# A change to a kernel

A Trainium2 kernel in Tile. Each change is traced through the code before it is run; then its result is given, and at the end why.

## The inputs

From the reference program:

~~~python
D_MODEL = 1024
BATCH = 1
SEQ = 1024
DEPTH = 1
CTX_LEN = 256
GRID_W = 64
HG_HEADS = 4
HG_DK = 128
HG_DV = 128
HG_WIDTH = HG_HEADS * HG_DK
HG_CHUNK = 64
RG_WIDTH = 512
RG_BLOCKS = 8
RG_BLOCK = RG_WIDTH // RG_BLOCKS
RG_CONV = 4
RG_C = 8.0
MIX_WIDTH = HG_WIDTH + RG_WIDTH
IN_COLS = 5 * HG_WIDTH + 2 * RG_WIDTH
D_FF = -(-8 * D_MODEL // (3 * 256)) * 256
N_MOD = 6
EPS = 1e-6
kernel_name = 'hybrid_hgrn2_rglru_prefix_dit_block'
_drawn_inputs = setup_inputs
def setup_inputs(seed: int = 0) -> dict:
    key = jax.random.key(seed)
    ks = jax.random.split(key, 24)
    def nrm(k, shape, scale):
        return scale * jax.random.normal(k, shape, jnp.float32)
    a0 = jax.random.uniform(ks[16], (DEPTH, 2, RG_WIDTH), jnp.float32, 0.9, 0.999)
    s = a0 ** (1.0 / RG_C)
    return {
        'x': nrm(ks[0], (BATCH, SEQ, D_MODEL), 1.0),
        'c': nrm(ks[1], (BATCH, D_MODEL), 1.0),
        'ctx': nrm(ks[2], (BATCH, CTX_LEN, D_MODEL), 1.0),
        'c_ctx': nrm(ks[3], (D_MODEL,), 1.0),
        'w_mod': nrm(ks[4], (DEPTH, D_MODEL, N_MOD * D_MODEL), 0.5 * D_MODEL ** -0.5),
        'b_mod': nrm(ks[5], (DEPTH, N_MOD * D_MODEL), 0.02),
        'norm_g': 1.0 + nrm(ks[6], (DEPTH, 4, D_MODEL), 0.02),
        'w_in': nrm(ks[7], (DEPTH, D_MODEL, IN_COLS), D_MODEL ** -0.5),
        'hg_lb_logits': nrm(ks[8], (DEPTH, 2, HG_WIDTH), 1.0),
        'hg_gnorm': 1.0 + nrm(ks[9], (DEPTH, HG_DV), 0.02),
        'rg_conv_w': nrm(ks[10], (DEPTH, RG_CONV, RG_WIDTH), RG_CONV ** -0.5),
        'rg_conv_b': nrm(ks[11], (DEPTH, RG_WIDTH), 0.02),
        'rg_w_a': nrm(ks[12], (DEPTH, 2, RG_BLOCKS, RG_BLOCK, RG_BLOCK), RG_BLOCK ** -0.5),
        'rg_b_a': nrm(ks[13], (DEPTH, 2, RG_WIDTH), 0.02),
        'rg_w_x': nrm(ks[14], (DEPTH, 2, RG_BLOCKS, RG_BLOCK, RG_BLOCK), RG_BLOCK ** -0.5),
        'rg_b_x': nrm(ks[15], (DEPTH, 2, RG_WIDTH), 0.02),
        'rg_lambda': jnp.log(s) - jnp.log1p(-s),
        'w_out': nrm(ks[17], (DEPTH, MIX_WIDTH, D_MODEL), MIX_WIDTH ** -0.5),
        'w_ffn_gate': nrm(ks[18], (DEPTH, D_MODEL, D_FF), D_MODEL ** -0.5),
        'w_ffn_up': nrm(ks[19], (DEPTH, D_MODEL, D_FF), D_MODEL ** -0.5),
        'w_ffn_down': nrm(ks[20], (DEPTH, D_FF, D_MODEL), D_FF ** -0.5),
    }
def setup_inputs(seed=0):
    import zlib
    import numpy as np
    out = dict(_drawn_inputs(seed))
    spreads = {}
    factors = {'ctx': 3.455,
     'norm_g': 4.122,
     'hg_gnorm': 76.477,
     'rg_b_a': 105.462,
     'rg_b_x': 92.507,
     'rg_conv_b': 8.404,
     'c_ctx': 3.589}
    for name, (base, spread) in spreads.items():
        noise = np.random.default_rng([zlib.crc32(name.encode()), seed]).standard_normal(out[name].shape)
        drawn = base * np.exp(spread * noise) if base else spread * noise
        out[name] = jnp.asarray(drawn.astype(out[name].dtype))
    for name, factor in factors.items():
        out[name] = (out[name] * factor).astype(out[name].dtype)
    return out
~~~

## The kernel

This version passes the check below. Parts that the changes do not touch are left out, as marked.

~~~python
from contextlib import ExitStack
import numpy as np
import concourse.bass as bass
import concourse.tile as tile
from concourse import mybir
from concourse._compat import with_exitstack
F32 = mybir.dt.float32
F32R = mybir.dt.float32r
U8 = mybir.dt.uint8
AF = mybir.ActivationFunctionType
ALU = mybir.AluOpType
PSUM = bass.MemoryType.PSUM
DRAM = bass.MemoryType.DRAM
P = 128
D = 1024
KD = D // P
SEQ = 1024
CTX = 256
T = SEQ + CTX
HW_ = 512
NH = 4
FF = 2816
KF = FF // P
EPS = 1e-6
NR = 77
LEVELS = (1, 2, 4, 8, 16, 32)
def level_masks():
    s = np.arange(P)[:, None]
    t = np.arange(P)[None, :]
    out = [s == t]
    for m in LEVELS:
        out.append((s // (2 * m) == t // (2 * m)) & (s // m != t // m))
    return np.concatenate([x.astype(np.float32) for x in out], axis=1)
def view(base, off, dims):
    return bass.AP(base.tensor, base.offset + off, [base.ap[0], *dims])
@with_exitstack
def block_kernel(ctx: ExitStack, tc: tile.TileContext, x, c, cx, c_ctx, w_mod, b_mod, norm_g, w_in, lb_logits, gnorm,
                 conv_w, conv_b, w_a, b_a, w_x, b_x, lam, w_out, w_g, w_u, w_d, identity, masks, out):
    nc = tc.nc
    V, S, G, PE, SP = nc.vector, nc.scalar, nc.gpsimd, nc.tensor, nc.sync
    const = ctx.enter_context(tc.tile_pool(name="const", bufs=1))
    dram = ctx.enter_context(tc.tile_pool(name="dram", bufs=1, space=DRAM))
    psm = ctx.enter_context(tc.tile_pool(name="psm", bufs=4, space=PSUM))
    psx = ctx.enter_context(tc.tile_pool(name="psx", bufs=4, space=PSUM))
    sm = ctx.enter_context(tc.tile_pool(name="sm", bufs=4))
    def ps_mm():
        return psm.tile([P, 512], F32, tag="mm", name="mm")
    def ps_x():
        return psx.tile([P, 512], F32, tag="px", name="px")
    OMG = ((0, 4), (4, 7), (7, 8))
    om_d = [[dram.tile([e - a, P, 512], F32, name=f"om_d{a}{b}") for b in range(2)] for a, e in OMG]
    g_d = [[dram.tile([P, 512], F32, name=f"g_d{n}_{j}") for j in range(KF // 2)] for n in range(7)]
    mod_d = [dram.tile([1, D], F32, name=f"mod_d{j}") for j in range(4)]
    x1_d = [dram.tile([P, D], F32, name=f"x1_d{i}") for i in range(8)]
    ident = const.tile([P, P], F32, name="ident")
    SP.dma_start(ident, identity)
    rowc = const.tile([16, P], F32, name="rowc")
    SP.dma_start(rowc[0:8], c)
    SP.dma_start(rowc[8:16], c_ctx)
    rows = const.tile([NR, P], F32, name="rows")
    r0 = 0
    offs, small = {}, []
    for name, src, n in (("lb", lb_logits, 8), ("cw", conv_w, 16), ("cb", conv_b, 4), ("ba", b_a, 8), ("bx", b_x, 8), ("lam", lam, 8),
                         ("gn", gnorm, 1), ("bm", b_mod[0:16], 16), ("g0", norm_g[0:8], 8)):
        small.append((rows[r0:r0 + n], src))
        offs[name] = r0
        r0 += n
    mask = const.tile([P, 7, P], U8, name="mask")
    neg_half = const.tile([P, 8], F32, name="neg_half")
    V.memset(neg_half, -0.5)
    ones = const.tile([P, 1], F32, name="ones")
    V.memset(ones, 1.0)
    zeros = const.tile([P, CTX], F32, name="zeros")
    V.memset(zeros, 0.0)
    pt = ps_x()
    PE.transpose(pt[:, :16], rowc, ident[:16, :16])
    cc = const.tile([P, 16], F32, name="cc")
    cs = const.tile([P, 16], F32, name="cs")
    V.tensor_copy(cc, pt[:, :16])
    S.activation(cs, pt[:, :16], AF.Sigmoid)
    c2 = const.tile([P, KD, 2], F32, name="c2")
    V.tensor_mul(c2, cs.rearrange("p (v k) -> p k v", v=2), cc.rearrange("p (v k) -> p k v", v=2))
    cols = const.tile([P, NR], F32, name="cols")
    def col(name, j, n=1):
        return cols[:, offs[name] + j:offs[name] + j + n]
    def view1(ap, j):
        return ap[8 * j:8 * j + 8].rearrange("(o a) p -> o (a p)", o=1)
    def rstd_from(sumsq, n, width):
        ms = sm.tile([P, 4], F32, tag="ms", name="ms")
        V.tensor_scalar(ms[:, :width], sumsq, 1.0 / n, EPS, op0=ALU.mult, op1=ALU.add)
        rs = sm.tile([P, 4], F32, tag="rs", name="rs")
        G.tensor_tensor(rs[:, :width], ms[:, :width], neg_half[:, :width], op=ALU.pow)
        return rs
    def split(hi, lo, src):
        S.activation(hi, src, AF.Copy)
        V.tensor_sub(lo, src, hi.bitcast(F32))
    def mm3(ps, lh, ll, rh, rl, first, last):
        PE.matmul(ps, lh, rh, start=first, stop=False)
        PE.matmul(ps, lh, rl, start=False, stop=False)
        PE.matmul(ps, ll, rh, start=False, stop=last)
    def pool(name, side="left"):
        return tc.tile_pool(name=name, bufs=1, side=side, reuse_waits="tile")
    ph1 = ExitStack()
    hpool = ph1.enter_context(pool("hpool"))
    wpool = ph1.enter_context(pool("wpool"))
    BL = ((0, 512), (512, 512), (1024, 256))
    hh = [hpool.tile([P, KD, n], F32R, name=f"hh{b}") for b, (_, n) in enumerate(BL)]
    hl = [hpool.tile([P, KD, n], F32R, name=f"hl{b}") for b, (_, n) in enumerate(BL)]
    prepped = {}
    def prep_w(c0):
        raw = wpool.tile([P, KD, P], F32, tag="raw", name="raw", bufs=2)
        SP.dma_start(raw, w_in[:, c0:c0 + P].rearrange("(k p) f -> p k f", p=P))
        hi = wpool.tile([P, KD, P], F32R, tag="whi", name="whi", bufs=2)
        lo = wpool.tile([P, KD, P], F32R, tag="wlo", name="wlo", bufs=2)
        split(hi, lo, raw)
        prepped[c0] = hi, lo
    def inproj(c0, blocks, evac):
        if c0 not in prepped:
            prep_w(c0)
        hi, lo = prepped.pop(c0)
        for b in blocks:
            n = BL[b][1]
            ps = ps_mm()
            for k in range(KD):
                mm3(ps[:, :n], hi[:, k, :], lo[:, k, :], hh[b][:, k, :], hl[b][:, k, :], k == 0, k == KD - 1)
            evac(b, ps[:, :n])
    with pool("st") as st:
        xt = {}
        def load_x(b):
            for i in range(4 * b, 4 * b + (4 if b < 2 else 2)):
                xt[i] = st.tile([P, D], F32, tag="xt", name="xt", bufs=8)
                SP.dma_start(xt[i], x[i * P:(i + 1) * P, :] if i < 8 else cx[(i - 8) * P:(i - 7) * P, :])
        def norm_x(b):
            for i in range(4 * b, 4 * b + (4 if b < 2 else 2)):
                ss = sm.tile([P, 1], F32, tag="ss", name="ss")
                jk = st.tile([P, D], F32, tag="jk", name="jk")
                S.activation(jk, xt[i], AF.Square, accum_out=ss)
                rs = rstd_from(ss, D, 1)
                V.tensor_scalar_mul(xt[i], xt[i], rs[:, 0:1])
        def turn(b, k):
            pt = ps_x()
            n = BL[b][1]
            for i in range(n // P):
                PE.transpose(pt[:, i * P:(i + 1) * P], xt[4 * b + i][:, k * P:(k + 1) * P], ident)
            return pt[:, :n]
        pm = [ps_mm() for _ in range(4)]
        wms = []
        def load_wm(k):
            wms.append(st.tile([P, 2 * D], F32, tag="wm", name="wm", bufs=3))
            SP.dma_start(wms[k], w_mod[k * P:(k + 1) * P, 0:2 * D])
        with tc.manual_schedule(engines={nc.sync.engine}):
            for k in range(2):
                load_wm(k)
# ... lines 154 to 163 left out
            mk = st.tile([P, 7 * P], F32, name="mk")
            SP.dma_start(mk, masks)
        for k in range(KD):
            for n in range(4):
                PE.matmul(pm[n][:2, :], c2[:, k, :], wms[k][:, n * 512:(n + 1) * 512], start=(k == 0), stop=(k == KD - 1))
        norm_x(0)
        xa = st.tile([P, KD, 512], F32, name="xa")
        for k in range(KD):
            S.activation(xa[:, k, :], turn(0, k), AF.Copy)
        pt = ps_x()
        PE.transpose(pt[:, :NR], rows, ident[:NR, :NR])
        V.tensor_copy(cols, pt[:, :NR])
        la = const.tile([P, 8], F32, name="la")
        lg = const.tile([P, 8], F32, name="lg")
        ls = const.tile([P, 8], F32, name="ls")
        ls2 = const.tile([P, 8], F32, name="ls2")
        lp = const.tile([P, 8], F32, name="lp")
        S.activation(la, col("lam", 0, 8), AF.Abs)
        S.activation(lg, la, AF.Sigmoid, scale=-1.0)
# ... lines 183 to 189 left out
        V.scalar_tensor_tensor(lp, lp, 1.0, ls, op0=ALU.add, op1=ALU.mult)
        V.tensor_scalar_min(la, col("lam", 0, 8), 0.0)
        V.scalar_tensor_tensor(la, lp, -2.0, la, op0=ALU.mult, op1=ALU.add)
        loga = const.tile([P, 8], F32, name="loga")
        nloga = const.tile([P, 8], F32, name="nloga")
        V.tensor_scalar_mul(loga, la, 8.0)
        V.tensor_scalar_mul(nloga, la, -8.0)
        lbe = const.tile([P, 8], F32, name="lbe")
        lbr = const.tile([P, 8], F32, name="lbr")
        lb = const.tile([P, 8], F32, name="lb")
        omlb = const.tile([P, 8], F32, name="omlb")
# ... lines 201 to 203 left out
        V.tensor_mul(lbe, lbe, lbr)
        V.tensor_sub(lb, lbe, lbe)
        V.tensor_scalar(omlb, lb, -1.0, 1.0, op0=ALU.mult, op1=ALU.add)
        mrow = st.tile([2, 2 * D], F32, name="mrow")
        for n in range(4):
            if n % 2:
                V.tensor_copy(mrow[:, n * 512:(n + 1) * 512], pm[n][:2, :])
            else:
                S.activation(mrow[:, n * 512:(n + 1) * 512], pm[n][:2, :], AF.Copy)
        pt = ps_x()
        for j in range(16):
            PE.transpose(pt[:, 2 * j:2 * j + 2], mrow[:, j * P:(j + 1) * P], ident[0:2, 0:2])
        mcol = st.tile([P, 16, 2], F32, name="mcol")
        V.tensor_add(mcol, pt[:, 0:32].rearrange("p (j v) -> p j v", v=2), col("bm", 0, 16).unsqueeze(2).to_broadcast([P, 16, 2]))
        V.scalar_tensor_tensor(mcol[:, 8:16, :], mcol[:, 8:16, :], 1.0, col("g0", 0, 8).unsqueeze(2).to_broadcast([P, 8, 2]),
                               op0=ALU.add, op1=ALU.mult)
        for b in range(3):
            n = BL[b][1]
# ... lines 222 to 224 left out
            for k in range(KD):
                src = turn(b, k) if b else xa[:, k, :]
                hf = st.tile([P, 512], F32, tag="hf", name="hf", bufs=3)
                S.activation(hh[b][:, k, :], src, AF.Identity, bias=mcol[:, k, v:v + 1], scale=mcol[:, 8 + k, v:v + 1])
                V.tensor_scalar(hf[:, :n], src, mcol[:, 8 + k, v:v + 1], mcol[:, k, v:v + 1], op0=ALU.mult, op1=ALU.add)
                V.tensor_sub(hl[b][:, k, :], hf[:, :n], hh[b][:, k, :].bitcast(F32))
        V.tensor_copy(mask.rearrange("p a b -> p (a b)"), mk)
    cur = [None]
    def slot(tag, shape, bufs):
        return cur[0].tile(shape, F32, tag=tag, name=tag, bufs=bufs)
    def mod_rows():
        for j in range(4):
            for n in range(2):
                acc = slot("acc", [P, 512], 1)
                c0 = (2 + j) * D + n * 512
                for k in range(KD):
                    rw = slot("on", [P, 4, P], 2).rearrange("p a b -> p (a b)")
                    SP.dma_start(rw, w_mod[k * P:(k + 1) * P, c0:c0 + 512])
                    if k == 0:
                        V.tensor_scalar_mul(acc, rw, c2[:, k, 0:1])
                    else:
                        V.scalar_tensor_tensor(acc, rw, c2[:, k, 0:1], acc, op0=ALU.mult, op1=ALU.add)
                    yield
                ps = ps_x()
                PE.matmul(ps[0:1, :], ones, acc, start=True, stop=True)
                br, gr = (slot("kt", [P, 4, P], 2).rearrange("p a b -> p (a b)") for _ in range(2))
                SP.dma_start(br[0:1, :], view1(b_mod, 2 + j)[:, n * 512:(n + 1) * 512])
                V.tensor_add(br[0:1, :], br[0:1, :], ps[0:1, :])
                if j != 1:
                    SP.dma_start(gr[0:1, :], view1(norm_g, {0: 1, 2: 2, 3: 3}[j])[:, n * 512:(n + 1) * 512])
                    V.scalar_tensor_tensor(br[0:1, :], br[0:1, :], 1.0 if j == 2 else 0.0, gr[0:1, :], op0=ALU.add, op1=ALU.mult)
                SP.dma_start(mod_d[j][:, n * 512:(n + 1) * 512], br[0:1, :])
    steps = mod_rows()
    def mod_steps(h, n=2):
        for _ in range(n):
            next(steps, None)
    def rg_gates():
        bd = slot("bd", [P, 4, 4, P], 1)
        G.memset(bd, 0.0)
        for d in range(2):
            for w, src in ((0, w_a), (1, w_x)):
                for e in range(2):
                    SP.dma_start(bd[e * 64:(e + 1) * 64, :, 2 * d + w, e * 64:(e + 1) * 64],
                                 src[d].rearrange("(t e) i j -> e i t j", e=2)[e])
        return bd
    def rg_unit(t, bd):
        ul = slot("ul", [P, 16, 67], 1)
        uc = slot("uc", [P, 259], 1)
# ... lines 273 to 276 left out
        def ev_u(b, ps):
            if b < 2:
                S.activation(ul[:, 8 * b:8 * b + 8, 2:66], ps.rearrange("p (r w) -> p r w", w=64), AF.Copy)
            else:
                S.activation(uc[:, 2:258], ps, AF.Copy)
        inproj(5 * HW_ + t * P, (0, 1, 2), ev_u)
        v = slot("v", [P, T], 2)
        vl = v[:, 0:SEQ].rearrange("p (r w) -> p r w", w=64)
        S.activation(vl, ul[:, :, 0:64], AF.Identity, bias=col("cb", t), scale=col("cw", t))
        S.activation(v[:, SEQ:], uc[:, 0:CTX], AF.Identity, bias=col("cb", t), scale=col("cw", t))
        for j in range(1, 4):
            V.scalar_tensor_tensor(vl, ul[:, :, j:j + 64], col("cw", 4 * j + t), vl, op0=ALU.mult, op1=ALU.add)
            V.scalar_tensor_tensor(v[:, SEQ:], uc[:, j:j + CTX], col("cw", 4 * j + t), v[:, SEQ:], op0=ALU.mult, op1=ALU.add)
        gg = slot("gg", [P, SEQ], 2)
        def ev_g(b, ps):
            gx = slot("gx", [P, 512], 1)
            t2 = slot("t2", [P, 512], 1)
            S.activation(gx, ps, AF.Copy)
            S.activation(t2, gx, AF.Square, scale=0.044715 ** 0.5)
            V.scalar_tensor_tensor(t2, t2, 1.0, gx, op0=ALU.add, op1=ALU.mult)
            S.activation(t2, t2, AF.Sigmoid, scale=2.0 * (2.0 / np.pi) ** 0.5)
            V.tensor_mul(gg[:, b * 512:(b + 1) * 512], gx, t2)
        inproj(5 * HW_ + 512 + t * P, (0, 1), ev_g)
        rr, xx, tt = [], [], []
        for d in range(2):
            r = slot("r", [P, T], 2)
# ... lines 303 to 313 left out
            xx.append(ii)
            tt.append(th)
        for d in range(2):
            j = 4 * d + t
            S.activation(rr[d], rr[d], AF.Exp, scale=loga[:, j:j + 1])
            a2 = slot("a2", [P, T], 1)
            S.activation(a2, rr[d], AF.Square)
            V.scalar_tensor_tensor(tt[d], a2, 1.0, tt[d], op0=ALU.add, op1=ALU.mult)
        hs = []
        for d in range(2):
# ... lines 324 to 326 left out
            def fl(a, o, n):
                return view(a, o + n - 1, [(-1, n)]) if d else a[:, o:o + n]
# ... lines 329 to 336 left out
    def hg_unit(h):
        q = slot("q", [P, SEQ], 1)
        f = slot("f", [P, 2, T], 1)
        ww = [slot("ww", [P, 2, 512, 2], 2) for _ in range(2)]
        kc = slot("kc", [P, 2, CTX], 1)
        def ev_q(b, ps):
            s = slot("tmp", [P, 512], 2)
            S.activation(s, ps, AF.Sigmoid)
            V.tensor_mul(q[:, b * 512:(b + 1) * 512], s, ps)
            mod_steps(h)
        inproj(h * P, (0, 1), ev_q)
        for d in range(2):
            j = d * NH + h
            def ev_z(b, ps):
                o, n = BL[b]
                fv = f[:, d, o:o + n]
                kv = ww[b][:, 1, :, d] if b < 2 else kc[:, d, :]
                S.activation(fv, ps, AF.Sigmoid)
                S.activation(kv, ps, AF.Sigmoid, scale=-1.0)
                S.activation(fv, fv, AF.Identity, bias=lb[:, j:j + 1], scale=omlb[:, j:j + 1])
                S.activation(kv, kv, AF.Copy, scale=omlb[:, j:j + 1])
                mod_steps(h)
            inproj((1 + d) * HW_ + h * P, (0, 1, 2), ev_z)
        vt = slot("vt", [P, 10, P], 1)
        def ev_v(b, ps):
            n = BL[b][1]
            tmp = slot("tmp", [P, 512], 2)
            S.activation(tmp[:, :n], ps, AF.Copy)
            pv = ps_x()
            for i in range(n // P):
                PE.transpose(pv[:, i * P:(i + 1) * P], tmp[:, i * P:(i + 1) * P], ident)
            S.activation(vt[:, 4 * b:4 * b + n // P, :].rearrange("p a b -> p (a b)"), pv[:, :n], AF.Copy)
        inproj(3 * HW_ + h * P, (0, 1, 2), ev_v)
        s_t = [slot("st", [P, 8, P], 2) for _ in range(2)]
        for d in range(2):
            fc = f[:, d, SEQ:]
            pr = slot("pr", [P, CTX], 1)
            if d == 0:
                V.tensor_tensor_scan(view(pr, CTX - 1, [(-1, CTX)]), view(fc, CTX - 1, [(-1, CTX)]), zeros[:, :CTX],
                                     initial=1.0, op0=ALU.mult, op1=ALU.add)
                V.tensor_mul(kc[:, 0, 0:CTX - 1], kc[:, 0, 0:CTX - 1], pr[:, 1:CTX])
            else:
                V.tensor_tensor_scan(pr, fc, zeros[:, :CTX], initial=1.0, op0=ALU.mult, op1=ALU.add)
                V.tensor_mul(kc[:, 1, 1:CTX], kc[:, 1, 1:CTX], pr[:, 0:CTX - 1])
        pk = ps_x()
        for d in range(2):
            for i in range(2):
# ... lines 384 to 392 left out
        at = [slot("at", [P, 4, P], 2) for _ in range(2)]
# ... lines 394 to 433 left out
        for b, d in ((0, 0), (1, 1), (1, 0), (0, 1)):
# ... lines 435 to 445 left out
            for cc in cs_:
                i = cc % 4
                nx = cc + 1 if d == 0 else cc - 1
                V.scalar_tensor_tensor(s_t[d][:, nx, :], s_t[d][:, cc, :], tot[b][0][:, d, i:i + 1], pu[:, i * P:(i + 1) * P],
                                       op0=ALU.mult, op1=ALU.add)
        for b in range(2):
            po = ps_x()
            for i in range(4):
                cc = 4 * b + i
# ... lines 455 to 458 left out
            ss = sm.tile([P, 4], F32, tag="ss4", name="ss4")
            jk = slot("jk", [P, P], 1)
            for i in range(4):
                S.activation(jk, po[:, i * P:(i + 1) * P], AF.Square, accum_out=ss[:, i:i + 1])
            rs = rstd_from(ss, P, 4)
            on = slot("on", [P, 4, P], 2)
            V.tensor_mul(on, po.rearrange("p (c t) -> p c t", c=4), rs.unsqueeze(2).to_broadcast([P, 4, P]))
            pt = ps_x()
            for i in range(4):
                PE.transpose(pt[:, i * P:(i + 1) * P], on[:, i, :], ident)
            S.activation(og[h][:, b * 512:(b + 1) * 512], pt, AF.Copy, scale=col("gn", 0))
    ogp = ph1.enter_context(pool("ogp"))
    og = [ogp.tile([P, SEQ], F32, name=f"og{h}") for h in range(NH)]
    with pool("hgp", "right") as cur[0]:
        for h in range(NH):
            hg_unit(h)
# ... lines 475 to 482 left out
    woh = [wop.tile([P, D], F32R, name=f"woh{k}") for k in range(KD)]
    wol = [wop.tile([P, D], F32R, name=f"wol{k}") for k in range(KD)]
    for h in range(NH):
        def ev_gt(b, ps):
            s = ogp.tile([P, 512], F32, tag="sg", name="sg", bufs=2)
            S.activation(s, ps, AF.Sigmoid)
            V.tensor_mul(s, s, ps)
            V.tensor_mul(s, s, og[h][:, b * 512:(b + 1) * 512])
            SP.dma_start(om_d[1][b][h] if h < 3 else om_d[2][b][0], s)
        inproj(4 * HW_ + h * P, (0, 1), ev_gt)
    for k in range(KD):
        r = (k + NH) % KD * P
        raw = wpool.tile([P, KD, P], F32, tag="raw", name="raw", bufs=2).rearrange("p a b -> p (a b)")
        SP.dma_start(raw, w_out[r:r + P, :])
        split(woh[k], wol[k], raw)
    ph1.close()
    ph3 = ExitStack()
    bp = ph3.enter_context(pool("bp"))
    whl = ph3.enter_context(pool("whl"))
    rawp = [ph3.enter_context(pool("raw0"))]
    bop = {n: [bp.tile([P, 4, 512], F32R, name=f"{n}{s}") for s in "hl"] for n in ("b11", "b21")}
    fst = ExitStack()
    fpool = fst.enter_context(pool("fpool"))
    ff = [fpool.tile([P, KD, 512], F32, name=f"f{b}") for b in range(2)]
    def wsplit(src):
        hi = whl.tile([P, 4, P], F32R, tag="wh", name="wh", bufs=4)
        lo = whl.tile([P, 4, P], F32R, tag="wl", name="wl", bufs=4)
        split(hi, lo, src)
        return hi, lo
    def load_ffn(p, src, j):
        raw = p.tile([P, KD, 2 * P], F32, tag="raw", name="raw")
        SP.dma_start(raw, src[:, 2 * j * P:(2 * j + 2) * P].rearrange("(k p) f -> p k f", p=P))
        return raw
    def prod(ps, lh, n):
        rh, rl = bop[n]
        for k in range(4):
            mm3(ps, lh[0][:, k, :], lh[1][:, k, :], rh[:, k, :], rl[:, k, :], k == 0, k == 3)
    def both(ops, bn, mk_ps):
        ps = [mk_ps(), mk_ps()]
        for i in range(2):
            prod(ps[i], wsplit(ops[i]), bn)
        return ps
    def put(n, src, k):
        split(bop[n][0][:, k, :], bop[n][1][:, k, :], src)
    x1p = fst.enter_context(pool("x1p"))
    op_st = ExitStack()
    op = op_st.enter_context(pool("op"))
    mg = op.tile([P, 3, D], F32, name="mg")
    for j in range(3):
        SP.dma_start(mg[:, j, :], mod_d[j].to_broadcast([P, D]))
    def om_load(i):
        omp = op if i % 2 else wop
        oml = omp.tile([P, KD, P], F32R, tag="oml", name="oml")
        omh = omp.tile([P, KD, P], F32R, tag="omh", name="omh")
        b, o = i // 4, (i % 4) * P
        for m, (a, e) in enumerate(OMG):
            raw = wop.tile([P, 4, P], F32, tag="omr", name="omr", bufs=2)
            SP.dma_start(raw[:, 0:e - a, :], om_d[m][b][:, :, o:o + P].rearrange("k p t -> p k t"))
            split(omh[:, a:e, :], oml[:, a:e, :], raw[:, 0:e - a, :])
        return omh, oml
    def out_mm(om):
        po = [ps_mm(), ps_mm()]
        for k in range(KD):
            for n in range(2):
                h = slice(n * 512, (n + 1) * 512)
                mm3(po[n], om[0][:, k, :], om[1][:, k, :], woh[k][:, h], wol[k][:, h], k == 0, k == KD - 1)
        return po
    def out_chain(i, po):
        xr = op.tile([P, D], F32, tag="xr", name="xr", bufs=2)
        SP.dma_start(xr, x[i * P:(i + 1) * P, :])
        ss = sm.tile([P, 2], F32, tag="ss2", name="ss2")
        x1 = x1p.tile([P, D], F32, tag="x1", name="x1", bufs=2)
        for n in range(2):
            S.activation(x1[:, n * 512:(n + 1) * 512], po[n], AF.Square, accum_out=ss[:, n:n + 1])
        s1 = sm.tile([P, 1], F32, tag="s1", name="s1")
# ... lines 558 to 564 left out
        sq = sm.tile([P, 1], F32, tag="s1", name="s1")
        S.activation(x1, xr, AF.Square, accum_out=sq)
# ... lines 567 to 570 left out
    def out_turn(i, x1):
        b, o = i // 4, (i % 4) * P
        for g in range(2):
            pt = ps_x()
            for k in range(4):
                PE.transpose(pt[:, k * P:(k + 1) * P], x1[:, (4 * g + k) * P:(4 * g + k + 1) * P], ident)
            S.activation(ff[b][:, 4 * g:4 * g + 4, o:o + P], pt.rearrange("p (k t) -> p k t", k=4), AF.Copy)
    def right_sums(i):
        if i >= 4:
            t = slice((i - 4) * P, (i - 3) * P)
            b11, b21, b12, b22 = ff[0][:, 0:4, t], ff[0][:, 4:8, t], ff[1][:, 0:4, t], ff[1][:, 4:8, t]
            V.tensor_sub(b12, b22, b12)
            V.tensor_add(b11, b11, b12)
            V.tensor_sub(b21, b21, b11)
    prev = None
    for i in range(8):
        po = out_mm(om_load(i))
        if prev is not None:
# ... lines 589 to 591 left out
        if i == 4:
            for k in range(KD):
                put("b11" if k < 4 else "b21", ff[0][:, k, :], k % 4)
    raws = [[load_ffn(rawp[0], w_g, 0)]]
    op_st.close()
    ph2.close()
    for n in range(3):
        rawp.append(ph3.enter_context(pool(f"raw{n + 1}", "right")))
    raws[0].append(load_ffn(rawp[1], w_u, 0))
    raws.append([load_ffn(rawp[2], w_g, 1), load_ffn(rawp[3], w_u, 1)])
    tp = ph3.enter_context(pool("tp", "right"))
    for n in ("t2", "t3", "t4", "t1", "b22"):
        bop[n] = [tp.tile([P, 4, 512], F32R, name=f"{n}{s}") for s in "hl"]
    def first(j):
        yield both([r[:, 0:4, 0:P] for r in raws[j]], "b11", ps_mm)
        yield both([r[:, 4:8, 0:P] for r in raws[j]], "b21", ps_x)
    begun = [list(first(0))]
    out_turn(7, prev)
    right_sums(7)
    begun.append(list(first(1)))
    for n, b, k0 in (("t2", 0, 0), ("t3", 1, 0), ("t4", 0, 4)):
        for k in range(4):
            put(n, ff[b][:, k0 + k, :], k)
    for k in range(4):
        V.tensor_sub(ff[1][:, k, :], ff[1][:, k + 4, :], ff[0][:, k, :])
        put("t1", ff[1][:, k, :], k)
    for k in range(4):
# ... lines 619 to 621 left out
    def ev(tag, bufs):
        return evp.tile([P, 512], F32, tag=tag, name=tag, bufs=bufs)
    for j in range(KF // 2):
        if j > 1:
            raws.append([load_ffn(rawp[(2 * j + i) % 4], w, j) for i, w in enumerate((w_g, w_u))])
            begun.append(list(first(j)))
        px, py = begun[j]
        g = {n: ev("g" + n, m) for n, m in (("11", 2), ("12", 1), ("21", 1), ("22", 1))}
        def gated(n, up):
            S.activation(g[n], g[n], AF.Silu)
            V.tensor_mul(g[n], g[n], up)
# ... lines 633 to 638 left out
        gated("11", cu)
        ops = {n: [] for n in ("s2", "s3", "a22", "s1", "s4")}
        for r in raws[j]:
            a11, a12, a21, a22 = r[:, 0:4, 0:P], r[:, 4:8, 0:P], r[:, 0:4, P:], r[:, 4:8, P:]
            V.tensor_add(a21, a21, a22)
            V.tensor_sub(a11, a21, a11)
            V.tensor_sub(a12, a12, a11)
            for n, t in (("s2", a11), ("s3", a11), ("a22", a22), ("s1", a21), ("s4", a12)):
                ops[n].append(t)
        px = both(ops["s2"], "t2", ps_mm)
# ... lines 649 to 651 left out
        py = both(ops["s3"], "t3", ps_x)
# ... lines 653 to 655 left out
        px = both(ops["a22"], "t4", ps_mm)
# ... lines 657 to 660 left out
        py = both(ops["s1"], "t1", ps_x)
# ... lines 662 to 665 left out
        px = both(ops["s4"], "b22", ps_mm)
# ... lines 667 to 676 left out
        for n, t in ((1, q2), (3, q3), (5, q1), (6, q4)):
            SP.dma_start(g_d[n][j], t)
    ph3.close()
    with pool("gsp", "right") as gsp, pool("wdp") as wdp:
        NJ = KF // 2
        wd = []
        for j in range(KF):
            wd.append((gsp if j in (0, 2, 4) else wdp).tile([P, D], F32, name=f"wd{j}"))
        lo_, hi_ = slice(0, 512), slice(512, 1024)
        def left(n, j):
            raw = gsp.tile([P, 512], F32, tag="gr", name="gr", bufs=3)
            SP.dma_start(raw, g_d[n][j])
            h = gsp.tile([P, 512], F32R, tag="gh", name="gh", bufs=5)
            lo = gsp.tile([P, 512], F32R, tag="gl", name="gl", bufs=5)
            split(h, lo, raw)
            return h, lo
        def right(n, j):
            a, b = wd[2 * j], wd[2 * j + 1]
            if n == 0:
                SP.dma_start(a[:, lo_], w_d[2 * j * P:(2 * j + 1) * P, lo_])
                src = a[:, lo_]
            elif n == 1:
                SP.dma_start(a[:, hi_], w_d[2 * j * P:(2 * j + 1) * P, hi_])
                SP.dma_start(b, w_d[(2 * j + 1) * P:(2 * j + 2) * P, :])
                V.tensor_sub(a[:, hi_], b[:, hi_], a[:, hi_])
                V.tensor_add(a[:, lo_], a[:, lo_], a[:, hi_])
                src = a[:, lo_]
            elif n == 3:
                src = a[:, hi_]
            elif n == 4:
                V.tensor_sub(a[:, hi_], b[:, lo_], a[:, lo_])
                src = a[:, hi_]
            elif n == 5:
                V.tensor_sub(a[:, lo_], b[:, hi_], a[:, lo_])
                src = a[:, lo_]
            else:
                src = b[:, hi_ if n == 6 else lo_]
            h = gsp.tile([P, 512], F32R, tag="wh", name="wh", bufs=5)
            lo = gsp.tile([P, 512], F32R, tag="wl", name="wl", bufs=5)
            split(h, lo, src)
            return h, lo
        def down(n, acc, hold=0):
            held = []
            for j in range(NJ):
                l, r = left(n, j), right(n, j)
                if j >= NJ - hold:
                    held.append((l, r))
                    continue
                for i in range(4):
                    mm3(acc[i], l[0][:, i * P:(i + 1) * P], l[1][:, i * P:(i + 1) * P], r[0], r[1], j == 0, j == NJ - 1)
            for i in range(4 if hold else 0):
                for m, (l, r) in enumerate(held):
                    mm3(acc[i], l[0][:, i * P:(i + 1) * P], l[1][:, i * P:(i + 1) * P], r[0], r[1], False, m == hold - 1)
                yield i
        def run(n, mk_ps):
            acc = [mk_ps() for _ in range(4)]
            for _ in down(n, acc):
                pass
            return acc
        ya, yb = [], []
        px = run(0, ps_x)
        p1 = [wdp.tile([P, 512], F32, name=f"p1{i}") for i in range(4)]
        for i in range(4):
            S.activation(p1[i], px[i], AF.Copy)
        ya = [wdp.tile([P, D], F32, name=f"ya{i}") for i in range(4)]
        yb = [wdp.tile([P, D], F32, name=f"yb{i}") for i in range(4)]
        m5 = wdp.tile([P, D], F32, name="m5")
        SP.dma_start(m5, mod_d[3].to_broadcast([P, D]))
        ssa = sm.tile([P, 4], F32, name="ssa")
        ssb = sm.tile([P, 4], F32, name="ssb")
        jk = wdp.tile([P, 512], F32, name="jk")
        def done_half(y, i, ss, h):
            S.activation(jk, y[i][:, h], AF.Square, accum_out=ss[:, i:i + 1])
            V.tensor_mul(y[i][:, h], y[i][:, h], m5[:, h])
        py = run(1, ps_mm)
        for i in range(4):
            V.tensor_add(ya[i][:, hi_], p1[i], py[i])
        px = run(3, ps_x)
        for i in range(4):
            V.tensor_add(yb[i][:, hi_], ya[i][:, hi_], px[i])
        py = run(4, ps_mm)
# ... lines 758 to 760 left out
        px = run(5, ps_x)
        def finish(y, i, r, ss, h):
            xr = wdp.tile([P, D], F32, tag="xr", name="xr", bufs=3)
            SP.dma_start(xr, x1_d[r // P])
            s2 = sm.tile([P, 1], F32, tag="s2", name="s2")
            S.activation(jk, y[:, h], AF.Square, accum_out=s2)
            V.tensor_add(s2, s2, ss[:, i:i + 1])
            rs = rstd_from(s2, D, 1)
            V.tensor_mul(y[:, h], y[:, h], m5[:, h])
            for n in (lo_, hi_):
                V.scalar_tensor_tensor(y[:, n], y[:, n], rs[:, 0:1], xr[:, n], op0=ALU.mult, op1=ALU.add)
            SP.dma_start(out[r:r + P, :], y)
        for i in range(4):
            V.tensor_add(yb[i][:, hi_], yb[i][:, hi_], px[i])
            V.tensor_add(ya[i][:, hi_], ya[i][:, hi_], px[i])
        py = run(6, ps_mm)
        for i in range(4):
            finish(yb[i], i, 512 + i * P, ssb, hi_)
        for i in range(4):
            V.tensor_add(ya[i][:, hi_], ya[i][:, hi_], py[i])
            done_half(ya, i, ssa, hi_)
        px = [ps_x() for _ in range(4)]
        for i in down(2, px, 4):
            V.tensor_add(ya[i][:, lo_], p1[i], px[i])
            finish(ya[i], i, i * P, ssa, lo_)
_SHAPES = {
    'x': (SEQ, D), 'c': (8, P), 'ctx': (CTX, D), 'c_ctx': (8, P), 'w_mod': (D, 6 * D), 'b_mod': (48, P), 'norm_g': (32, P),
    'w_in': (D, 7 * HW_), 'hg_lb_logits': (8, P), 'hg_gnorm': (1, P), 'rg_conv_w': (16, P), 'rg_conv_b': (4, P),
    'rg_w_a': (2, 8, 64, 64), 'rg_b_a': (8, P), 'rg_w_x': (2, 8, 64, 64), 'rg_b_x': (8, P), 'rg_lambda': (8, P),
    'w_out': (D, D), 'w_ffn_gate': (D, FF), 'w_ffn_up': (D, FF), 'w_ffn_down': (FF, D),
}
def kernel(**inputs):
# ... lines 793 to 800 left out
    for name, a in arrays.items():
        args.append(nc.dram_tensor(name, a.shape, mybir.dt.from_np(a.dtype), kind="ExternalInput").ap())
    args.append(nc.dram_tensor("out_0", (SEQ, D), F32, kind="ExternalOutput").ap())
# ... lines 804 to 808 left out
~~~

## The check

Each version is built for the chip and then run in the instruction-level simulator with its race detector on. The run must end, and the outputs must be finite and agree with the reference within bounds. A version can fail by a data race, a semaphore race, a deadlock, NaN or inf, wrong values, a read of memory that it has not written, or a refusal by the build. The simulator fills memory that was never written with NaN and refuses most reads of bytes that still belong to an earlier tile. Tile gives a tile its slot at its first write; tiles of one tag take their slots in the order in which the code first writes them, while other ready work may be reordered; a deadlock over slots is found when the kernel is built.

## Change 1, to the kernel above

~~~diff
--- before.py
+++ after.py
@@ -54,10 +54,12 @@
     x1_d = [dram.tile([P, D], F32, name=f"x1_d{i}") for i in range(8)]
     ident = const.tile([P, P], F32, name="ident")
     SP.dma_start(ident, identity)
-    rowc = const.tile([16, P], F32, name="rowc")
+    setup = ExitStack()
+    tmp0 = setup.enter_context(tc.tile_pool(name="tmp0", bufs=1, side="right"))
+    rowc = tmp0.tile([16, P], F32, name="rowc")
     SP.dma_start(rowc[0:8], c)
     SP.dma_start(rowc[8:16], c_ctx)
-    rows = const.tile([NR, P], F32, name="rows")
+    rows = tmp0.tile([NR, P], F32, name="rows")
     r0 = 0
     offs, small = {}, []
     for name, src, n in (("lb", lb_logits, 8), ("cw", conv_w, 16), ("cb", conv_b, 4), ("ba", b_a, 8), ("bx", b_x, 8), ("lam", lam, 8),
@@ -70,7 +72,7 @@
     V.memset(neg_half, -0.5)
     ones = const.tile([P, 1], F32, name="ones")
     V.memset(ones, 1.0)
-    zeros = const.tile([P, CTX], F32, name="zeros")
+    zeros = const.tile([P, 1], F32, name="zeros")
     V.memset(zeros, 0.0)
     pt = ps_x()
     PE.transpose(pt[:, :16], rowc, ident[:16, :16])
@@ -80,6 +82,9 @@
     S.activation(cs, pt[:, :16], AF.Sigmoid)
     c2 = const.tile([P, KD, 2], F32, name="c2")
     V.tensor_mul(c2, cs.rearrange("p (v k) -> p k v", v=2), cc.rearrange("p (v k) -> p k v", v=2))
+    c4 = const.tile([P, KD, 4], F32R, name="c4")
+    S.activation(c4[:, :, 0:2], c2, AF.Copy)
+    V.tensor_sub(c4[:, :, 2:4], c2, c4[:, :, 0:2].bitcast(F32))
     cols = const.tile([P, NR], F32, name="cols")
     def col(name, j, n=1):
         return cols[:, offs[name] + j:offs[name] + j + n]
@@ -146,8 +151,9 @@
         pm = [ps_mm() for _ in range(4)]
         wms = []
         def load_wm(k):
-            wms.append(st.tile([P, 2 * D], F32, tag="wm", name="wm", bufs=3))
-            SP.dma_start(wms[k], w_mod[k * P:(k + 1) * P, 0:2 * D])
+            wms.append(st.tile([P, 2, D], F32, tag="wm", name="wm", bufs=2))
+            for n in range(2):
+                SP.dma_start(wms[k][:, n, :], w_mod[k * P:(k + 1) * P, n * D:(n + 1) * D])
         with tc.manual_schedule(engines={nc.sync.engine}):
             for k in range(2):
                 load_wm(k)
@@ -165,7 +171,11 @@
             SP.dma_start(mk, masks)
         for k in range(KD):
             for n in range(4):
-                PE.matmul(pm[n][:2, :], c2[:, k, :], wms[k][:, n * 512:(n + 1) * 512], start=(k == 0), stop=(k == KD - 1))
+                wh = st.tile([P, 512], F32R, tag="wmh", name="wmh", bufs=3)
+                wl = st.tile([P, 512], F32R, tag="wml", name="wml", bufs=3)
+                split(wh, wl, wms[k][:, n // 2, n % 2 * 512:(n % 2 + 1) * 512])
+                for i, w in enumerate((wh, wl)):
+                    PE.matmul(pm[n][:4, :], c4[:, k, :], w, start=(k == 0 and i == 0), stop=(k == KD - 1 and i == 1))
         norm_x(0)
         xa = st.tile([P, KD, 512], F32, name="xa")
         for k in range(KD):
@@ -204,17 +214,20 @@
         V.tensor_mul(lbe, lbe, lbr)
         V.tensor_sub(lb, lbe, lbe)
         V.tensor_scalar(omlb, lb, -1.0, 1.0, op0=ALU.mult, op1=ALU.add)
-        mrow = st.tile([2, 2 * D], F32, name="mrow")
+        mrow = st.tile([4, 2 * D], F32, name="mrow")
         for n in range(4):
             if n % 2:
-                V.tensor_copy(mrow[:, n * 512:(n + 1) * 512], pm[n][:2, :])
+                V.tensor_copy(mrow[:, n * 512:(n + 1) * 512], pm[n][:4, :])
             else:
-                S.activation(mrow[:, n * 512:(n + 1) * 512], pm[n][:2, :], AF.Copy)
+                S.activation(mrow[:, n * 512:(n + 1) * 512], pm[n][:4, :], AF.Copy)
         pt = ps_x()
         for j in range(16):
-            PE.transpose(pt[:, 2 * j:2 * j + 2], mrow[:, j * P:(j + 1) * P], ident[0:2, 0:2])
+            PE.transpose(pt[:, 4 * j:4 * j + 4], mrow[:, j * P:(j + 1) * P], ident[0:4, 0:4])
         mcol = st.tile([P, 16, 2], F32, name="mcol")
-        V.tensor_add(mcol, pt[:, 0:32].rearrange("p (j v) -> p j v", v=2), col("bm", 0, 16).unsqueeze(2).to_broadcast([P, 16, 2]))
+        ptv = pt[:, 0:64].rearrange("p (j h v) -> p j h v", h=2, v=2)
+        V.tensor_copy(mcol, ptv[:, :, 1, :])
+        V.tensor_add(mcol, mcol, ptv[:, :, 0, :])
+        V.tensor_add(mcol, mcol, col("bm", 0, 16).unsqueeze(2).to_broadcast([P, 16, 2]))
         V.scalar_tensor_tensor(mcol[:, 8:16, :], mcol[:, 8:16, :], 1.0, col("g0", 0, 8).unsqueeze(2).to_broadcast([P, 8, 2]),
                                op0=ALU.add, op1=ALU.mult)
         for b in range(3):
@@ -229,6 +242,7 @@
                 V.tensor_scalar(hf[:, :n], src, mcol[:, 8 + k, v:v + 1], mcol[:, k, v:v + 1], op0=ALU.mult, op1=ALU.add)
                 V.tensor_sub(hl[b][:, k, :], hf[:, :n], hh[b][:, k, :].bitcast(F32))
         V.tensor_copy(mask.rearrange("p a b -> p (a b)"), mk)
+    setup.close()
     cur = [None]
     def slot(tag, shape, bufs):
         return cur[0].tile(shape, F32, tag=tag, name=tag, bufs=bufs)
@@ -238,13 +252,14 @@
                 acc = slot("acc", [P, 512], 1)
                 c0 = (2 + j) * D + n * 512
                 for k in range(KD):
-                    rw = slot("on", [P, 4, P], 2).rearrange("p a b -> p (a b)")
+                    rw = ogp.tile([P, 4, P], F32, tag="on", name="on", bufs=2).rearrange("p a b -> p (a b)")
                     SP.dma_start(rw, w_mod[k * P:(k + 1) * P, c0:c0 + 512])
                     if k == 0:
                         V.tensor_scalar_mul(acc, rw, c2[:, k, 0:1])
                     else:
                         V.scalar_tensor_tensor(acc, rw, c2[:, k, 0:1], acc, op0=ALU.mult, op1=ALU.add)
                     yield
+                yield
                 ps = ps_x()
                 PE.matmul(ps[0:1, :], ones, acc, start=True, stop=True)
                 br, gr = (slot("kt", [P, 4, P], 2).rearrange("p a b -> p (a b)") for _ in range(2))
@@ -280,22 +295,21 @@
             else:
                 S.activation(uc[:, 2:258], ps, AF.Copy)
         inproj(5 * HW_ + t * P, (0, 1, 2), ev_u)
+        run_later()
         v = slot("v", [P, T], 2)
         vl = v[:, 0:SEQ].rearrange("p (r w) -> p r w", w=64)
-        S.activation(vl, ul[:, :, 0:64], AF.Identity, bias=col("cb", t), scale=col("cw", t))
-        S.activation(v[:, SEQ:], uc[:, 0:CTX], AF.Identity, bias=col("cb", t), scale=col("cw", t))
+        V.tensor_scalar(vl, ul[:, :, 0:64], col("cw", t), col("cb", t), op0=ALU.mult, op1=ALU.add)
+        V.tensor_scalar(v[:, SEQ:], uc[:, 0:CTX], col("cw", t), col("cb", t), op0=ALU.mult, op1=ALU.add)
         for j in range(1, 4):
             V.scalar_tensor_tensor(vl, ul[:, :, j:j + 64], col("cw", 4 * j + t), vl, op0=ALU.mult, op1=ALU.add)
             V.scalar_tensor_tensor(v[:, SEQ:], uc[:, j:j + CTX], col("cw", 4 * j + t), v[:, SEQ:], op0=ALU.mult, op1=ALU.add)
         gg = slot("gg", [P, SEQ], 2)
         def ev_g(b, ps):
-            gx = slot("gx", [P, 512], 1)
-            t2 = slot("t2", [P, 512], 1)
-            S.activation(gx, ps, AF.Copy)
-            S.activation(t2, gx, AF.Square, scale=0.044715 ** 0.5)
-            V.scalar_tensor_tensor(t2, t2, 1.0, gx, op0=ALU.add, op1=ALU.mult)
+            t2 = slot("t2", [P, 512], 2)
+            S.activation(t2, ps, AF.Square, scale=0.044715 ** 0.5)
+            V.scalar_tensor_tensor(t2, t2, 1.0, ps, op0=ALU.add, op1=ALU.mult)
             S.activation(t2, t2, AF.Sigmoid, scale=2.0 * (2.0 / np.pi) ** 0.5)
-            V.tensor_mul(gg[:, b * 512:(b + 1) * 512], gx, t2)
+            V.tensor_mul(gg[:, b * 512:(b + 1) * 512], t2, ps)
         inproj(5 * HW_ + 512 + t * P, (0, 1), ev_g)
         rr, xx, tt = [], [], []
         for d in range(2):
@@ -317,7 +331,7 @@
             j = 4 * d + t
             S.activation(rr[d], rr[d], AF.Exp, scale=loga[:, j:j + 1])
             a2 = slot("a2", [P, T], 1)
-            S.activation(a2, rr[d], AF.Square)
+            V.tensor_mul(a2, rr[d], rr[d])
             V.scalar_tensor_tensor(tt[d], a2, 1.0, tt[d], op0=ALU.add, op1=ALU.mult)
         hs = []
         for d in range(2):
@@ -345,6 +359,7 @@
             V.tensor_mul(q[:, b * 512:(b + 1) * 512], s, ps)
             mod_steps(h)
         inproj(h * P, (0, 1), ev_q)
+        run_later()
         for d in range(2):
             j = d * NH + h
             def ev_z(b, ps):
@@ -372,11 +387,11 @@
             fc = f[:, d, SEQ:]
             pr = slot("pr", [P, CTX], 1)
             if d == 0:
-                V.tensor_tensor_scan(view(pr, CTX - 1, [(-1, CTX)]), view(fc, CTX - 1, [(-1, CTX)]), zeros[:, :CTX],
+                V.tensor_tensor_scan(view(pr, CTX - 1, [(-1, CTX)]), view(fc, CTX - 1, [(-1, CTX)]), zeros.to_broadcast([P, CTX]),
                                      initial=1.0, op0=ALU.mult, op1=ALU.add)
                 V.tensor_mul(kc[:, 0, 0:CTX - 1], kc[:, 0, 0:CTX - 1], pr[:, 1:CTX])
             else:
-                V.tensor_tensor_scan(pr, fc, zeros[:, :CTX], initial=1.0, op0=ALU.mult, op1=ALU.add)
+                V.tensor_tensor_scan(pr, fc, zeros.to_broadcast([P, CTX]), initial=1.0, op0=ALU.mult, op1=ALU.add)
                 V.tensor_mul(kc[:, 1, 1:CTX], kc[:, 1, 1:CTX], pr[:, 0:CTX - 1])
         pk = ps_x()
         for d in range(2):
@@ -448,6 +463,7 @@
                 nx = cc + 1 if d == 0 else cc - 1
                 V.scalar_tensor_tensor(s_t[d][:, nx, :], s_t[d][:, cc, :], tot[b][0][:, d, i:i + 1], pu[:, i * P:(i + 1) * P],
                                        op0=ALU.mult, op1=ALU.add)
+        ons = []
         for b in range(2):
             po = ps_x()
             for i in range(4):
@@ -461,12 +477,20 @@
             for i in range(4):
                 S.activation(jk, po[:, i * P:(i + 1) * P], AF.Square, accum_out=ss[:, i:i + 1])
             rs = rstd_from(ss, P, 4)
-            on = slot("on", [P, 4, P], 2)
+            on = ogp.tile([P, 4, P], F32, tag="on", name="on", bufs=2)
             V.tensor_mul(on, po.rearrange("p (c t) -> p c t", c=4), rs.unsqueeze(2).to_broadcast([P, 4, P]))
-            pt = ps_x()
-            for i in range(4):
-                PE.transpose(pt[:, i * P:(i + 1) * P], on[:, i, :], ident)
-            S.activation(og[h][:, b * 512:(b + 1) * 512], pt, AF.Copy, scale=col("gn", 0))
+            ons.append(on)
+        def turn_out():
+            for b, on in enumerate(ons):
+                pt = ps_x()
+                for i in range(4):
+                    PE.transpose(pt[:, i * P:(i + 1) * P], on[:, i, :], ident)
+                S.activation(og[h][:, b * 512:(b + 1) * 512], pt, AF.Copy, scale=col("gn", 0))
+        later.append(turn_out)
+    later = []
+    def run_later():
+        while later:
+            later.pop(0)()
     ogp = ph1.enter_context(pool("ogp"))
     og = [ogp.tile([P, SEQ], F32, name=f"og{h}") for h in range(NH)]
     with pool("hgp", "right") as cur[0]:
@@ -499,7 +523,7 @@
     ph3 = ExitStack()
     bp = ph3.enter_context(pool("bp"))
     whl = ph3.enter_context(pool("whl"))
-    rawp = [ph3.enter_context(pool("raw0"))]
+    rawp = ph3.enter_context(pool("raw00"))
     bop = {n: [bp.tile([P, 4, 512], F32R, name=f"{n}{s}") for s in "hl"] for n in ("b11", "b21")}
     fst = ExitStack()
     fpool = fst.enter_context(pool("fpool"))
@@ -509,10 +533,13 @@
         lo = whl.tile([P, 4, P], F32R, tag="wl", name="wl", bufs=4)
         split(hi, lo, src)
         return hi, lo
-    def load_ffn(p, src, j):
-        raw = p.tile([P, KD, 2 * P], F32, tag="raw", name="raw")
-        SP.dma_start(raw, src[:, 2 * j * P:(2 * j + 2) * P].rearrange("(k p) f -> p k f", p=P))
+    raw_at = {(0, 0): rawp}
+    def load_half(j, w, h):
+        raw = raw_at[j % 2, h].tile([P, 4, 2 * P], F32, tag=f"r{w}", name=f"r{w}")
+        SP.dma_start(raw, (w_g, w_u)[w][h * 512:(h + 1) * 512, 2 * j * P:(2 * j + 2) * P].rearrange("(k p) f -> p k f", p=P))
         return raw
+    def load_ffn(j):
+        raws.append(tuple(tuple(load_half(j, w, h) for h in range(2)) for w in range(2)))
     def prod(ps, lh, n):
         rh, rl = bop[n]
         for k in range(4):
@@ -582,6 +609,7 @@
             V.tensor_sub(b12, b22, b12)
             V.tensor_add(b11, b11, b12)
             V.tensor_sub(b21, b21, b11)
+    raw0 = [load_half(0, w, 0) for w in range(2)]
     prev = None
     for i in range(8):
         po = out_mm(om_load(i))
@@ -592,26 +620,28 @@
         if i == 4:
             for k in range(KD):
                 put("b11" if k < 4 else "b21", ff[0][:, k, :], k % 4)
-    raws = [[load_ffn(rawp[0], w_g, 0)]]
     op_st.close()
     ph2.close()
-    for n in range(3):
-        rawp.append(ph3.enter_context(pool(f"raw{n + 1}", "right")))
-    raws[0].append(load_ffn(rawp[1], w_u, 0))
-    raws.append([load_ffn(rawp[2], w_g, 1), load_ffn(rawp[3], w_u, 1)])
+    for at in ((0, 1), (1, 0), (1, 1)):
+        raw_at[at] = ph3.enter_context(pool(f"raw{at[0]}{at[1]}", "right"))
+    raws = []
+    raw0 += [load_half(0, w, 1) for w in range(2)]
+    raws.append(((raw0[0], raw0[2]), (raw0[1], raw0[3])))
+    load_ffn(1)
     tp = ph3.enter_context(pool("tp", "right"))
     for n in ("t2", "t3", "t4", "t1", "b22"):
         bop[n] = [tp.tile([P, 4, 512], F32R, name=f"{n}{s}") for s in "hl"]
     def first(j):
-        yield both([r[:, 0:4, 0:P] for r in raws[j]], "b11", ps_mm)
-        yield both([r[:, 4:8, 0:P] for r in raws[j]], "b21", ps_x)
+        yield both([r[0][:, :, 0:P] for r in raws[j]], "b11", ps_mm)
+        yield both([r[1][:, :, 0:P] for r in raws[j]], "b21", ps_x)
     begun = [list(first(0))]
     out_turn(7, prev)
     right_sums(7)
-    begun.append(list(first(1)))
     for n, b, k0 in (("t2", 0, 0), ("t3", 1, 0), ("t4", 0, 4)):
         for k in range(4):
             put(n, ff[b][:, k0 + k, :], k)
+        if n == "t2":
+            begun.append(list(first(1)))
     for k in range(4):
         V.tensor_sub(ff[1][:, k, :], ff[1][:, k + 4, :], ff[0][:, k, :])
         put("t1", ff[1][:, k, :], k)
@@ -623,7 +653,7 @@
         return evp.tile([P, 512], F32, tag=tag, name=tag, bufs=bufs)
     for j in range(KF // 2):
         if j > 1:
-            raws.append([load_ffn(rawp[(2 * j + i) % 4], w, j) for i, w in enumerate((w_g, w_u))])
+            load_ffn(j)
             begun.append(list(first(j)))
         px, py = begun[j]
         g = {n: ev("g" + n, m) for n, m in (("11", 2), ("12", 1), ("21", 1), ("22", 1))}
@@ -639,7 +669,7 @@
         gated("11", cu)
         ops = {n: [] for n in ("s2", "s3", "a22", "s1", "s4")}
         for r in raws[j]:
-            a11, a12, a21, a22 = r[:, 0:4, 0:P], r[:, 4:8, 0:P], r[:, 0:4, P:], r[:, 4:8, P:]
+            a11, a12, a21, a22 = r[0][:, :, 0:P], r[1][:, :, 0:P], r[0][:, :, P:], r[1][:, :, P:]
             V.tensor_add(a21, a21, a22)
             V.tensor_sub(a11, a21, a11)
             V.tensor_sub(a12, a12, a11)
@@ -680,14 +710,15 @@
     with pool("gsp", "right") as gsp, pool("wdp") as wdp:
         NJ = KF // 2
         wd = []
+        late = {j: gsp.tile([P, D], F32, name=f"wd{j}") for j in (20, 21)}
         for j in range(KF):
-            wd.append((gsp if j in (0, 2, 4) else wdp).tile([P, D], F32, name=f"wd{j}"))
+            wd.append(late[j] if j in late else (gsp if j in (0, 2, 4) else wdp).tile([P, D], F32, name=f"wd{j}"))
         lo_, hi_ = slice(0, 512), slice(512, 1024)
         def left(n, j):
             raw = gsp.tile([P, 512], F32, tag="gr", name="gr", bufs=3)
             SP.dma_start(raw, g_d[n][j])
-            h = gsp.tile([P, 512], F32R, tag="gh", name="gh", bufs=5)
-            lo = gsp.tile([P, 512], F32R, tag="gl", name="gl", bufs=5)
+            h = gsp.tile([P, 512], F32R, tag="gh", name="gh", bufs=6)
+            lo = gsp.tile([P, 512], F32R, tag="gl", name="gl", bufs=6)
             split(h, lo, raw)
             return h, lo
         def right(n, j):
@@ -711,8 +742,8 @@
                 src = a[:, lo_]
             else:
                 src = b[:, hi_ if n == 6 else lo_]
-            h = gsp.tile([P, 512], F32R, tag="wh", name="wh", bufs=5)
-            lo = gsp.tile([P, 512], F32R, tag="wl", name="wl", bufs=5)
+            h = gsp.tile([P, 512], F32R, tag="wh", name="wh", bufs=6)
+            lo = gsp.tile([P, 512], F32R, tag="wl", name="wl", bufs=6)
             split(h, lo, src)
             return h, lo
         def down(n, acc, hold=0):
@@ -769,7 +800,7 @@
             V.tensor_mul(y[:, h], y[:, h], m5[:, h])
             for n in (lo_, hi_):
                 V.scalar_tensor_tensor(y[:, n], y[:, n], rs[:, 0:1], xr[:, n], op0=ALU.mult, op1=ALU.add)
-            SP.dma_start(out[r:r + P, :], y)
+                SP.dma_start(out[r:r + P, n], y[:, n])
         for i in range(4):
             V.tensor_add(yb[i][:, hi_], yb[i][:, hi_], px[i])
             V.tensor_add(ya[i][:, hi_], ya[i][:, hi_], px[i])
@@ -780,7 +811,7 @@
             V.tensor_add(ya[i][:, hi_], ya[i][:, hi_], py[i])
             done_half(ya, i, ssa, hi_)
         px = [ps_x() for _ in range(4)]
-        for i in down(2, px, 4):
+        for i in down(2, px, 5):
             V.tensor_add(ya[i][:, lo_], p1[i], px[i])
             finish(ya[i], i, i * P, ssa, lo_)
 _SHAPES = {
~~~

### Trace

1. The hunks, in order.
- `rowc`, `rows` move to a right-side pool `tmp0`, closed after `st`.
- `zeros` shrinks to [128,1] and is broadcast into both scans.
- New `c4` [128,8,4] F32R, hi and lo of `c2`.
- `wm` becomes [128,2,1024], bufs 3 to 2, two DMAs each.
- The modulation matmuls use split `wmh`/`wml` into `pm[n][:4]`; `mrow` has 4 rows; `mcol` sums two halves.
- `mod_rows`: `rw` moves to `ogp`, tag `on`, bufs 2; one extra `yield` per group.
- `rg_unit`: `run_later()`, three ops move to VectorE, `gx` goes, `t2` bufs 2.
- `hg_unit`: `on` moves to `ogp`; its transposes become `turn_out`, run after the next `inproj(h * P, (0, 1), ev_q)`.
- FFN weights load as half tiles in `raw_at`; `first(1)` moves later.
- Down phase: `wd20`, `wd21` in `gsp`, four tags bufs 6, hold 5, output stored by halves.

2. Is the modulation product indexed correctly? `c4[:, k, :]` holds hi v0, hi v1, lo v0, lo v1, written by `S.activation(c4[:, :, 0:2], c2, AF.Copy)` and the `tensor_sub`. Each `pm[n]` gets 16 matmuls, `start` at k=0, i=0, `stop` at k=7, i=1, one group per bank. Slices: n=0 gives `[:,0,0:512]`, n=3 gives `[:,1,512:1024]`, which is columns 1536..2047 as before. Transpose j fills columns 4j..4j+3, and `(j h v)` with h=2, v=2 matches. `mcol` is first written by `V.tensor_copy(mcol, ptv[:, :, 1, :])`; each op has one PSUM input. The four cross terms sum to the full product.

3. Do two `wm` slots block? `wms[2]` needs `wms[0]` released by its four splits. Those need `wmh`/`wml` slots, freed by matmuls that need only `c4`, which comes from the `rowc` DMAs issued earlier. The loads for k≥2 are in lines left out; the printed chain has no cycle.

4. `tmp0`: the last read of `rows` is `PE.transpose(pt[:, :NR], rows, ...)` inside `st`, before `setup.close()`, and `hgp` opens on the right afterwards. `zeros` is memset in full before the scans read its one column.

5. Counting the generator. Per head the printed code calls `mod_steps` twice in `ev_q` and 2×3 times in `ev_z`, two steps each: 16 steps. Four heads give 64, equal to the 8 groups × 8 yields of the passing version, so the printed calls account for every yield. With the extra `yield` a group takes 9 steps:
- steps 1..8: `rw` k=0..7 of group 0; step 9: nothing.
- step 10: `ps = ps_x()` and `PE.matmul(ps[0:1, :], ones, acc, ...)` of group 0, then `rw` k=0 of group 1.
- steps 11..17: k=1..7; step 18: nothing; step 19: `ps` of group 1, then k=0 of group 2.
The `ps` matmuls fall on steps 10, 19, 28, 37, 46, 55, 64, 73.

6. Who holds the two `on` slots when head 1 starts? Head 0 ends at step 16, then writes `on` for b=0 and b=1 with `V.tensor_mul(on, po..., rs...)`. That takes both slots. Their only readers are the transposes of `turn_out`, coded after head 1's `ev_q` calls, which are steps 17..20. Step 17 does `SP.dma_start(rw, w_mod[...])` for k=7 of group 1 into a third tile of tag `on`, so it needs `ons[0]` or `ons[1]` released.

7. Can reordering release one? The transposes are otherwise ready, but they are the first writes of `pt = ps_x()`, tag `px`. Step 19's `ps` has the same tag, and its first write is coded earlier, in `ev_q` for b=1. Tiles of one tag are first written in code order, so both `pt` tiles come after `ps`. The chain:
- `rw` (step 17) waits for an `on` release;
- the release waits for `PE.transpose(pt[:, i * P:(i + 1) * P], on[:, i, :], ident)`;
- the first write of `pt` waits for the first write of `ps`;
- that matmul reads `acc`, whose last update is `V.scalar_tensor_tensor(acc, rw, c2[:, k, 0:1], acc, ...)` on the `rw` of step 17.
The chain returns to its start. Free `px` banks do not help, because the order of first writes binds and not the bank count. This is a cycle over slots, present on every schedule.

8. The other heads. Head 2's window is steps 33..36: `rw` k=5..7 of group 3 and an empty step, with `ps` at 37, after `run_later()`; there `turn_out` could go first. Head 3's window is 49..52, k=3..6 of group 5, with no `ps`. The nine steps beyond 64 and the call order of `rg_unit` are in lines left out. Head 1 alone suffices.

9. `rg_unit`. `tensor_scalar` with `col("cw", t)` and `col("cb", t)` computes scale times input plus bias with two fp32 pointer scalars. In `ev_g`, `t2` is first written by the Square of `ps`, and each VectorE op reads one PSUM tensor, the limit the Trainium skill's "PSUM — Partial Sum Buffer" sets. `a2 = rr*rr` equals the Square, with both inputs starting at partition 0. `later` is bound before any unit is called.

10. FFN halves. `load_half(j, w, h)` puts weight row h·512+k·128+p at `[p, k, :]`, the old `r[:, 4h+k, :]`. `raw0` is g0, u0, g1, u1, so `((raw0[0], raw0[2]), (raw0[1], raw0[3]))` is indexed by weight, then half. j=2 reuses the pools of j=0, whose readers are all coded in trip 0; j=10 follows j=8. Four pools of 2×4096 bytes equal the old 4×8192. `first(1)` still follows `out_turn(7, prev)`, so the two `px` banks it takes are free of those transposes.

11. Down phase. With hold 5, j=0..5 accumulate at once with `start` at j=0, j=6..10 are held, five live tiles in six slots, and `stop` comes at m=4. Each `out[r:r + P, n]` store follows its half's final write, and the two halves cover all 1024 columns. Bytes per partition: `wd` 90112, `gr` 6144, four tags 49152, `p1` 8192, `ya`/`yb` 32768, `m5` 4096, `jk` 2048, `xr` 12288, total 204800. `const` adds about 2496 and the nine printed `sm` tags 1152, giving 208448. The Trainium skill's "SBUF — State Buffer" leaves about 208 KiB, about 212,800 bytes, so about 4,400 remain. The first-phase total cannot be formed from the printed lines; `on` moves pools at the same 4096 bytes.

12. Weighing. The values, shapes and operands of steps 2 to 4 and 9 to 11 hold. The cycle of step 7 between tags `on` and `px` is certain if the step count of step 5 holds, and it would be met when the kernel is built, before any simulation. A refusal for space in the first phase is possible but unsupported by the printed lines. The forecast is a deadlock over slots at the start of head 1.

Verdict before the run: it deadlocks (chance of passing: 9 in 100).

### Result

The version deadlocked.

~~~text
DeadlockException: Deadlock detected!
Tile kt_1812 (needed by I-1814, InstDMACopy from kernel.py::266) is waiting for a slot of tag 'kt' (without tag= or offset=, a tile's tag is its name) of pool 'hgp' (bufs=2); all of that tag's slots are held by kt_1638, kt_1639.
Tile on_1605 (needed by I-1606, InstDMACopy from kernel.py::256) is waiting for a slot of tag 'on' (without tag= or offset=, a tile's tag is its name) of pool 'ogp' (bufs=2); all of that tag's slots are held by on_1539, on_1564.
Tile kl_2051 (needed by I-2052, InstActivation from kernel.py::429) is waiting for a slot of tag 'kl' (without tag= or offset=, a tile's tag is its name) of pool 'hgp' (bufs=3); all of that tag's slots are held by kl_2019, kl_2029, kl_2039.
Tile tmp_1989 (needed by I-1990, InstActivation from kernel.py::379) is waiting for a slot of tag 'tmp' (without tag= or offset=, a tile's tag is its name) of pool 'hgp' (bufs=2); all of that tag's slots are held by tmp_1923, tmp_1956.
Tile whi_2647 (needed by I-2649, InstActivation from kernel.py::100) is waiting for a slot of tag 'whi' (without tag= or offset=, a tile's tag is its name) of pool 'wpool' (bufs=2); all of that tag's slots are held by whi_2409, whi_2528.
Tile raw_3163 (needed by I-3164, InstDMACopy from kernel.py::117) is waiting for a slot of tag 'raw' (without tag= or offset=, a tile's tag is its name) of pool 'wpool' (bufs=2); all of that tag's slots are held by raw_2645, raw_3077.
Tile mm_2456 (needed by I-2457, InstMatmult from kernel.py::103) is waiting for a slot of tag 'mm' (without tag= or offset=, a tile's tag is its name) of pool 'psm' (bufs=4); all of that tag's slots are held by mm_1964, mm_2330, mm_2364, mm_2413.
Tile f_2320 (needed by I-2438, InstActivation from kernel.py::369) is waiting for a slot of tag 'f' (without tag= or offset=, a tile's tag is its name) of pool 'hgp' (bufs=1); all of that tag's slots are held by f_1567.
[cut]
~~~

## Trying a fix

Step 7 found it: `on_1605` at line 256 is step 17's `rw`; `on_1539` and `on_1564` are head 0's two normalized tiles, awaiting `turn_out`. `rw` can leave tag `on`; `ogp`'s existing two-buffer tag `sg` has its shape, and `ev_gt` uses it only later. The message is cut.

~~~diff
--- before.py
+++ after.py
@@ -253,5 +253,5 @@
                 c0 = (2 + j) * D + n * 512
                 for k in range(KD):
-                    rw = ogp.tile([P, 4, P], F32, tag="on", name="on", bufs=2).rearrange("p a b -> p (a b)")
+                    rw = ogp.tile([P, 512], F32, tag="sg", name="sg", bufs=2)
                     SP.dma_start(rw, w_mod[k * P:(k + 1) * P, c0:c0 + 512])
                     if k == 0:
~~~

Each `rw` now waits only for an earlier `rw`, whose reader is coded before it; the next `on` pair follows `run_later()`. The deferred transposes stay, and `sg` needs no bytes beyond those `ogp` already has for `ev_gt`. Two risks remain: the first-phase space total, and whether left-out lines drain all generator steps after the printed 64, since the extra `yield` makes 72 pauses. A full drain is likely. Chance of passing: 77 in 100.

The patched version passed the check.

The patched version passed, though it was not run on a chip. The patch cures the fault: `rw` no longer needs a slot that awaits `turn_out`, and the deferred transposes and extra `yield` stay. It gives up only the sharing of `on`; a later `sg` tile in `ev_gt` may wait for an `rw` reader. The drain was a guess at left-out lines; right outputs need the last group, so it ran. No hunk was tested alone.

## Why change 1 failed

The deciding rule, first writes of one tag in code order, is Tile's as the check states it. The printed message names no `px` wait, so that link rests on the rule and the code. The kernel before the change also shared tag `on` between `rw` and the normalized tiles, but it coded the transposes of each `on` straight after writing it, so no later `rw` stood between them.

On a chip. The build stops while the instructions are being ordered, so no program exists and nothing reaches a chip.

The trace in hindsight. Steps 5 to 7 decided it; their counts hold on recount (`ps` at steps 10, 19, up to 73). Step 5 rested on left-out lines adding no generator step before step 17, and step 6 on no `rg_unit` call, whose `run_later()` would run `turn_out`, between heads 0 and 1; the ids in the message agree with the latter, since `f_1567` of head 1 comes right after `on_1564`. Step 2's "each op has one PSUM input" is not exact: the last of the three `mcol` ops in place of the old add, which adds `col("bm", 0, 16)`, reads none, which is harmless. Step 10's "whose readers are all coded in trip 0" is false: `begun = [list(first(0))]` reads those tiles before the loop, which is harmless. Step 3 rested on the left-out `wm` loads, and steps 11 and 12 left first-phase space open; the patched version keeps those lines and pools, so both doubts close for the check. Step 8's view of heads 2 and 3 was not run with `rw` on tag `on`. No second fault showed.

To carry over. When a tile's readers are deferred, list every tile of its tag coded between its write and those readers and count them against `bufs`. If one must wait for a slot, check whether the deferred readers depend in any way on the waiting tile: for example by data, by a slot they need, or because they first-write a tile of a tag, such as `px`, whose earlier-coded tile depends on the waiting one.
